# A change to a kernel

A Trainium2 kernel in Tile for eight cores. Each change is traced through the code before it is run; then its result is given, and at the end why.

## The inputs

From the reference program:

~~~python
D_MODEL = 1024
BATCH = 1
SEQ = 2048
DEPTH = 2
CHUNK = 64
N_MIXERS = 2
N_ATTN_LAYERS = (DEPTH + 1) // 2
N_RNN_LAYERS = DEPTH // 2
ATTN_HEADS = 16
ATTN_HEAD_DIM = D_MODEL // ATTN_HEADS
ATTN_WIDTH = ATTN_HEADS * ATTN_HEAD_DIM
Q_BLOCK = 128
RNN_WIDTH = D_MODEL
RNN_BLOCK_WIDTH = 256
RNN_BLOCKS = RNN_WIDTH // RNN_BLOCK_WIDTH
CONV_WIDTH = 4
LRU_C = 8.0
DEEPNORM_ALPHA = (2.0 * DEPTH) ** 0.25
DEEPNORM_BETA = (8.0 * DEPTH) ** -0.25
LN_EPS = 1e-5
kernel_name = "fox_rglru_deepnorm_hybrid"
_drawn_inputs = setup_float32
def setup_float32(seed: int = 0) -> dict:
    key = jax.random.key(0)
    ks = jax.random.split(key, 16)
    nA, nR = N_ATTN_LAYERS, N_RNN_LAYERS
    f32 = jnp.float32
    x = jax.random.normal(ks[0], (BATCH, SEQ, D_MODEL), f32)
    ln_g = 1.0 + 0.02 * jax.random.normal(ks[1], (DEPTH, D_MODEL), f32)
    ln_b = 0.02 * jax.random.normal(ks[2], (DEPTH, D_MODEL), f32)
    attn_w_in = jax.random.normal(ks[3], (nA, D_MODEL, 4 * ATTN_WIDTH + ATTN_HEADS), f32) * D_MODEL ** -0.5
    attn_b_f = jax.random.uniform(ks[4], (nA, ATTN_HEADS), f32, 1.0, 4.0)
    attn_w_out = jax.random.normal(ks[5], (nA, ATTN_WIDTH, D_MODEL), f32) * (ATTN_WIDTH ** -0.5 * DEEPNORM_BETA)
    rnn_w_in = jax.random.normal(ks[6], (nR, D_MODEL, 2 * RNN_WIDTH), f32) * D_MODEL ** -0.5
    rnn_conv_w = jax.random.normal(ks[7], (nR, CONV_WIDTH, RNN_WIDTH), f32) * CONV_WIDTH ** -0.5
    rnn_conv_b = 0.02 * jax.random.normal(ks[8], (nR, RNN_WIDTH), f32)
    rnn_w_a = jax.random.normal(ks[9], (nR, RNN_BLOCKS, RNN_BLOCK_WIDTH, RNN_BLOCK_WIDTH), f32) * RNN_BLOCK_WIDTH ** -0.5
    rnn_b_a = 0.02 * jax.random.normal(ks[10], (nR, RNN_WIDTH), f32)
    rnn_w_i = jax.random.normal(ks[11], (nR, RNN_BLOCKS, RNN_BLOCK_WIDTH, RNN_BLOCK_WIDTH), f32) * RNN_BLOCK_WIDTH ** -0.5
    rnn_b_i = 0.02 * jax.random.normal(ks[12], (nR, RNN_WIDTH), f32)
    a0 = jax.random.uniform(ks[13], (nR, RNN_WIDTH), f32, 0.9, 0.999)
    rnn_lambda = jnp.log(a0) - jnp.log1p(-a0)
    rnn_w_out = jax.random.normal(ks[14], (nR, RNN_WIDTH, D_MODEL), f32) * (RNN_WIDTH ** -0.5 * DEEPNORM_BETA)
    return {
        "x": x, "ln_g": ln_g, "ln_b": ln_b,
        "attn_w_in": attn_w_in, "attn_b_f": attn_b_f, "attn_w_out": attn_w_out,
        "rnn_w_in": rnn_w_in, "rnn_conv_w": rnn_conv_w, "rnn_conv_b": rnn_conv_b,
        "rnn_w_a": rnn_w_a, "rnn_b_a": rnn_b_a, "rnn_w_i": rnn_w_i, "rnn_b_i": rnn_b_i,
        "rnn_lambda": rnn_lambda, "rnn_w_out": rnn_w_out,
    }
def setup_float32(seed=0):
    import zlib
    import numpy as np
    out = dict(_drawn_inputs(seed))
    spreads = {}
    factors = {'rnn_conv_b': 5.87, 'rnn_b_a': 64.0, 'rnn_b_i': 55.859}
    for name, (base, spread) in spreads.items():
        noise = np.random.default_rng([zlib.crc32(name.encode()), seed]).standard_normal(out[name].shape)
        drawn = base * np.exp(spread * noise) if base else spread * noise
        out[name] = __import__('jax').numpy.asarray(drawn.astype(out[name].dtype))
    for name, factor in factors.items():
        out[name] = (out[name] * factor).astype(out[name].dtype)
    return out
def setup_inputs():
    return {k: jnp.asarray(v).astype(jnp.bfloat16) for k, v in setup_float32(0).items()}
~~~

## The kernel

This version passes the check below. Lines that stand in the diff are not repeated here, as marked.

~~~python
import concourse.bass as bass
from concourse import mybir
ACT = mybir.ActivationFunctionType
ALU = mybir.AluOpType
AX = mybir.AxisListType
F32 = mybir.dt.float32
BF = mybir.dt.bfloat16
# ... lines 8 to 13 stand in the diff
    nc = tc.nc
    pid = nc.partition_id()
    x = ins["x"][0]
    w_in = ins["attn_w_in"][0]
    out = outs[0][0]
    P = 128
    with (
        tc.sbuf_pool(name="const", bufs=1) as cp,
        tc.sbuf_pool(name="work", bufs=1) as wp,
        tc.sbuf_pool(name="pt", bufs=4) as ptp,
        tc.psum_pool(name="ps_s", bufs=3) as ps_s,
# ... lines 25 to 32 stand in the diff
                nc.sync.dma_start(out=xo[h][q * 64:(q + 1) * 64, :], in_=x[bass.ds(pid * 64 + p * 512, 64), :])
        wqk = cp.tile([P, 2, 8, P], BF, name="wqk")
        for c in range(2):
            nc.scalar.dma_start(
                out=wqk[:, c], in_=w_in[:, bass.ds(pid * P + c * 1024, P)].rearrange("(k p) e -> p k e", p=P))
        wvg = cp.tile([P, 8, 258], BF, name="wvg")
        for c in range(2):
            nc.scalar.dma_start(
                out=wvg[:, :, c * P:(c + 1) * P],
                in_=w_in[:, bass.ds(pid * P + (c + 2) * 1024, P)].rearrange("(k p) e -> p k e", p=P))
        nc.scalar.dma_start(out=wvg[:, :, 256:258],
                            in_=w_in[:, bass.ds(pid * 2 + 4096, 2)].rearrange("(k p) e -> p k e", p=P))
        bfb = cp.tile([P, 2], BF, name="bfb")
        nc.scalar.dma_start(out=bfb[:], in_=ins["attn_b_f"][0:1, bass.ds(pid * 2, 2)].partition_broadcast(P))
        ident = cp.tile([P, P], BF, name="ident")
# ... lines 48 to 93 stand in the diff
                nc.tensor.transpose(tp[:, k, :], xo[h][:, k * P:(k + 1) * P], ident[:])
            for q in range(2):
                (nc.vector.tensor_copy if q == 0 else nc.scalar.copy)(
                    out=xto[:, 2 * h + q], in_=tp[:, :, q * 64:(q + 1) * 64])
        xtb = [cp.tile([P, 2, 8, 512], BF, name=f"xt{p}") for p in range(2)]
        xt = [xtb[p // 2][:, p % 2] for p in range(4)]
        with tc.collective(replica_groups=GROUPS, shared_outs=[t[:] for t in xtb], sems=4, stream="x") as cc:
            for p in range(4):
                cc.remote_dma_broadcast_einops(xt[p], xto[:, p], remote_sem=cc.sems[p],
# ... lines 103 to 130 stand in the diff
        for i in range(4):
            later(wo2[:, i * 2:(i + 1) * 2], wo2v[:, i * 2:(i + 1) * 2])
# ... lines 133 to 138 stand in the diff
                pp = ps_m.tile([P, 512], F32, name="pp", tag="m")
                for k in range(8):
                    nc.tensor.matmul(pp[:], lhsT=wqk[:, i, k], rhs=xt[c][:, k], start=k == 0, stop=k == 7)
# ... lines 142 to 147 stand in the diff
                pp = ps_m.tile([P, 512], F32, name="pp", tag="m")
                for k in range(8):
                    nc.tensor.matmul(pp[:, 0:258], lhsT=xt[c][:, k, t * P:(t + 1) * P], rhs=wvg[:, k],
                                     start=k == 0, stop=k == 7)
# ... lines 152 to 157 stand in the diff
            nc.scalar.activation(az[:], az[:], ACT.Ln, bias=1.0)
            ls = wp.tile([P, 4, 2], F32, name="ls")
            nc.vector.scalar_tensor_tensor(ls[:], z[:], 0.0, az[:], ALU.min, ALU.subtract)
            hi = lspp[:, 0, c * 4:(c + 1) * 4]
            lo = lspp[:, 1, c * 4:(c + 1) * 4]
            nc.vector.tensor_copy(out=hi, in_=ls[:])
            nc.vector.tensor_tensor(lo, ls[:], hi, ALU.subtract)
            cps = ps_m.tile([P, 4, 2], F32, name="cps", tag="m")
            cflat = cps[:].rearrange("p a b -> p (a b)")
            mms = [(cflat, ut, hi.rearrange("p a b -> p (a b)")), (cflat, ut, lo.rearrange("p a b -> p (a b)"))]
            for t in range(4):
                for i in range(2):
                    for u in range(t):
                        mms.append((cps[:, t], ones, lspp[:, i, c * 4 + u]))
                    if c > 0:
                        mms.append((cps[:, t], ones, runp[:, c, i]))
            for i, (o, l, r) in enumerate(mms):
                nc.tensor.matmul(o, lhsT=l[:], rhs=r, start=i == 0, stop=i == len(mms) - 1, skip_group_check=True)
            if c < 3:
                nc.vector.tensor_reduce(run[c + 1][:], ls[:].rearrange("p a b -> p b a"), AX.X, ALU.add)
                if c > 0:
                    nc.vector.tensor_tensor(run[c + 1][:], run[c + 1][:], run[c][:], ALU.add)
                nc.vector.tensor_copy(out=runp[:, c + 1, 0], in_=run[c + 1][:])
                nc.vector.tensor_tensor(runp[:, c + 1, 1], run[c + 1][:], runp[:, c + 1, 0], ALU.subtract)
            cum = wp.tile([P, 4, 2], F32, name="cum")
            nc.vector.tensor_copy(out=cum[:], in_=cps[:])
            r1 = wp.tile([P, 4, 2], F32, name="r1")
            cview = csrc[:].rearrange("p t (h b j) -> p t h b j", h=2, b=2)
            for piece in range(3):
                src = cum if piece == 0 else r1
                for h in range(2):
                    nc.vector.tensor_copy(out=cview[:, :, 1 - h, 0, piece], in_=src[:, :, h])
                    nc.vector.tensor_copy(out=cview[:, :, 1 - h, 1, piece], in_=src[:, :, h])
                if piece < 2:
                    for h in range(2):
                        nc.vector.tensor_tensor(r1[:, :, h], src[:, :, h], cview[:, :, 1 - h, 0, piece], ALU.subtract)
            ctp = ps_m.tile([P, 4, P], BF, name="ctp", tag="m")
            for t in range(4):
                nc.tensor.transpose(ctp[:, t], csrc[:, t], ident[:])
            cf = ctp[:].rearrange("p a b -> p (a b)")
            for h in range(2):
# ... lines 199 to 212 stand in the diff
                i0 = max(0, j - 4 * c)
                q0, w = c * 512 + i0 * P, 512 - i0 * P
                s = ps_s.tile([P, 512], F32, name="s", tag="s")
                nc.tensor.matmul(s[:, 0:w], lhsT=kh[h][:, j * P:(j + 1) * P], rhs=qh[h][:, q0:q0 + w],
                                 start=True, stop=True)
                pt = ptp.tile([P, 512], BF, name="pt", tag="pt")
                nc.scalar.activation(pt[:, 0:w], s[:, 0:w], ACT.Exp)
                if j >= 4 * c:
                    nc.gpsimd.affine_select(out=pt[:, 0:P], in_=pt[:, 0:P], pattern=[[1, P]], compare_op=ALU.is_ge,
                                            fill=0.0, base=0, channel_multiplier=-1)
                for i in range(i0, 4):
                    nc.tensor.matmul(po[:, i], lhsT=pt[:, (i - i0) * P:(i - i0 + 1) * P], rhs=vaug[:, j, h],
                                     start=n == 0, stop=j == 4 * c + 3 and i == 3, skip_group_check=True)
# ... lines 226 to 404 stand in the diff
~~~

## The check

Each version is built for the chip and then run in the instruction-level simulator with its race detector on. The run must end, and the outputs must be finite and agree with the reference within bounds. A version can fail by a data race, a semaphore race, a deadlock, NaN or inf, wrong values, a read of memory that it has not written, or a refusal by the build. The simulator fills memory that was never written with NaN and refuses most reads of bytes that still belong to an earlier tile. Tile gives a tile its slot at its first write; tiles of one tag take their slots in the order in which the code first writes them, while other ready work may be reordered; a deadlock over slots is found when the kernel is built.

## Change 1, to the kernel above

~~~diff
--- before.py
+++ after.py
@@ -8,6 +8,7 @@
 GROUPS = [list(range(8))]
 ALPHA = 4.0 ** 0.25
 EPS = 1e-5
+SAFE = 4900.0
 def input_shard_spec():
     return {}
 def kernel(tc, ins, outs):
@@ -25,8 +26,8 @@
         tc.psum_pool(name="ps_o", bufs=2) as ps_o,
         tc.psum_pool(name="ps_m", bufs=3) as ps_m,
     ):
-        og = cp.tile([P, 16, P], BF, name="og")
-        xo = [og[:, h * 8:(h + 1) * 8].rearrange("p a b -> p (a b)") for h in range(2)]
+        blk = pid & 3
+        xo = [cp.tile([P, 1024], BF, name=f"xo{h}") for h in range(2)]
         for h in range(2):
             for q in range(2):
                 p = 2 * h + q
@@ -48,46 +49,7 @@
         nc.gpsimd.memset(ident[:], 0.0)
         nc.gpsimd.affine_select(out=ident[:], in_=ident[:], pattern=[[-1, P]], compare_op=ALU.not_equal,
                                 fill=1.0, base=0, channel_multiplier=1)
-        ones = cp.tile([P, P], BF, name="ones")
-        nc.gpsimd.memset(ones[:], 1.0)
-        ut = cp.tile([P, P], BF, name="ut")
-        nc.gpsimd.affine_select(out=ut[:], in_=ones[:], pattern=[[1, P]], compare_op=ALU.is_ge,
-                                fill=0.0, base=0, channel_multiplier=-1)
-        qh = [cp.tile([P, 2048], BF, name=f"qh{h}") for h in range(2)]
-        kh = [cp.tile([P, 2048], BF, name=f"kh{h}") for h in range(2)]
-        for h in range(2):
-            b = 64 * (1 - h)
-            nc.vector.memset(qh[h][b:b + 64, :], 0.0)
-            nc.vector.memset(kh[h][b:b + 64, :], 0.0)
-            nc.vector.memset(kh[h][b:b + 3, :], 1.0)
-            nc.vector.memset(qh[h][b + 32:b + 35, :], -1.0)
-        vaug = cp.tile([P, 16, 2, 65], BF, name="vaug")
-        nc.gpsimd.memset(vaug[:, :, :, 64:65], 1.0)
-        gate = cp.tile([P, 16, P], BF, name="gate")
-        csrc = cp.tile([P, 4, P], BF, name="csrc")
-        nc.gpsimd.memset(csrc[:], 0.0)
-        vrows = cp.tile([80, P], BF, name="vrows")
-        for i, (name, l) in enumerate((("rnn_conv_b", 0), ("rnn_b_a", 0), ("rnn_b_i", 0), ("rnn_lambda", 0),
-                                       ("ln_g", 0), ("ln_b", 0))):
-            nc.sync.dma_start(out=vrows[i * 8:(i + 1) * 8, :], in_=ins[name][l].rearrange("(c p) -> c p", p=P))
-        nc.sync.dma_start(out=vrows[48:80, :], in_=ins["rnn_conv_w"][0].rearrange("t (c p) -> (t c) p", p=P))
-        pvp = ps_m.tile([P, 80], BF, name="pvp", tag="m")
-        nc.tensor.transpose(pvp[:], vrows[:], ident[0:80, 0:80])
-        pv = cp.tile([P, 10, 8], F32, name="pv")
-        nc.vector.tensor_copy(out=pv[:].rearrange("p a b -> p (a b)"), in_=pvp[:])
-        CB, BA, BI, LAM, G1, B1, CW = 0, 1, 2, 3, 4, 5, 6
-        hb = cp.tile([P, 2, 8], F32, name="hb")
-        nc.vector.tensor_scalar(hb[:], pv[:, BA:BI + 1, :], 0.5, None, ALU.mult)
-        spt = cp.tile([P, 3, 8], F32, name="spt")
-        nc.scalar.activation(spt[:, 0], pv[:, LAM], ACT.Abs)
-        nc.scalar.activation(spt[:, 1], spt[:, 0], ACT.Exp, scale=-1.0)
-        nc.scalar.activation(spt[:, 1], spt[:, 1], ACT.Ln, bias=1.0)
-        nc.vector.tensor_scalar(spt[:, 2], pv[:, LAM], 0.0, 4.0, ALU.min, ALU.mult)
-        sp4 = cp.tile([P, 8], F32, name="sp4")
-        nc.vector.scalar_tensor_tensor(sp4[:], spt[:, 1], -4.0, spt[:, 2], ALU.mult, ALU.add)
-        nhalf = cp.tile([P, 1], F32, name="nhalf")
-        nc.gpsimd.memset(nhalf[:], -0.5)
-        xto = wp.tile([P, 4, 8, 64], BF, name="xto", tag="la")
+        xto = wp.tile([P, 4, 8, 64], BF, name="xto", tag="xd")
         for h in range(2):
             tp = ps_m.tile([P, 8, P], BF, name="tp", tag="m")
             for k in range(8):
@@ -103,28 +65,79 @@
                                                repeat="R p k s -> S p k (R s)")
                 cc.wait_inc(cc.sems[p], 16, acquire=[xt[p]])
         sent_x = cc.last_trigger
+        ones = cp.tile([P, P], BF, name="ones")
+        nc.gpsimd.memset(ones[:], 1.0)
+        ut = cp.tile([P, P], BF, name="ut")
+        nc.gpsimd.affine_select(out=ut[:], in_=ones[:], pattern=[[1, P]], compare_op=ALU.is_ge,
+                                fill=0.0, base=0, channel_multiplier=-1)
+        blk2 = cp.tile([P, 2], BF, name="blk2")
+        nc.gpsimd.memset(blk2[:], 0.0)
+        for h in range(2):
+            nc.gpsimd.memset(blk2[h * 64:(h + 1) * 64, h:h + 1], 1.0)
+        qh = [cp.tile([P, 2048], BF, name=f"qh{h}") for h in range(2)]
+        kh = [cp.tile([P, 2048], BF, name=f"kh{h}") for h in range(2)]
+        for h in range(2):
+            b = 64 * (1 - h)
+            nc.gpsimd.memset(qh[h][b:b + 64, :], 0.0)
+            nc.vector.memset(kh[h][b:b + 64, :], 0.0)
+            nc.vector.memset(kh[h][b:b + 3, :], 1.0)
+            nc.gpsimd.memset(qh[h][b + 32:b + 35, :], -1.0)
+        vaug = cp.tile([P, 16, 2, 65], BF, name="vaug")
+        nc.gpsimd.memset(vaug[:, :, :, 64:65], 1.0)
+        gate = cp.tile([P, 16, P], BF, name="gate")
+        og = cp.tile([P, 16, P], BF, name="og")
+        csrc = cp.tile([P, 4, P], BF, name="csrc")
+        nc.gpsimd.memset(csrc[:], 0.0)
+        vrows = cp.tile([32, P], BF, name="vrows")
+        for i, name in enumerate(("rnn_conv_b", "rnn_b_a", "rnn_b_i", "rnn_lambda")):
+            nc.sync.dma_start(out=vrows[i * 2:(i + 1) * 2, :],
+                              in_=ins[name][0, bass.ds(blk * 256, 256)].rearrange("(c p) -> c p", p=P))
+        for t in range(4):
+            nc.sync.dma_start(out=vrows[8 + 2 * t:10 + 2 * t, :],
+                              in_=ins["rnn_conv_w"][0, t, bass.ds(blk * 256, 256)].rearrange("(c p) -> c p", p=P))
+        for i, name in enumerate(("ln_g", "ln_b")):
+            nc.sync.dma_start(out=vrows[16 + i * 8:24 + i * 8, :], in_=ins[name][0].rearrange("(c p) -> c p", p=P))
+        pvp = ps_m.tile([P, 32], BF, name="pvp", tag="m")
+        nc.tensor.transpose(pvp[:], vrows[:], ident[0:32, 0:32])
+        pv = cp.tile([P, 32], F32, name="pv")
+        nc.vector.tensor_copy(out=pv[:], in_=pvp[:])
+        cb, cw, g1, b1 = pv[:, 0:2], pv[:, 8:16], pv[:, 16:24], pv[:, 24:32]
+        hb = cp.tile([P, 4], F32, name="hb")
+        nc.vector.tensor_scalar(hb[:], pv[:, 2:6], 0.5, None, ALU.mult)
+        spt = cp.tile([P, 3, 2], F32, name="spt")
+        nc.scalar.activation(spt[:, 0], pv[:, 6:8], ACT.Abs)
+        nc.scalar.activation(spt[:, 1], spt[:, 0], ACT.Exp, scale=-1.0)
+        nc.scalar.activation(spt[:, 1], spt[:, 1], ACT.Ln, bias=1.0)
+        nc.vector.tensor_scalar(spt[:, 2], pv[:, 6:8], 0.0, 4.0, ALU.min, ALU.mult)
+        sp4 = cp.tile([P, 3, 2], F32, name="sp4")
+        nc.vector.scalar_tensor_tensor(sp4[:, 0], spt[:, 1], -4.0, spt[:, 2], ALU.mult, ALU.add)
+        nc.vector.tensor_scalar(sp4[:, 1], sp4[:, 0], -1.0, None, ALU.mult)
+        nc.vector.tensor_scalar(sp4[:, 2], sp4[:, 0], 2.0, None, ALU.mult)
+        diag = cp.tile([P, 8, P], BF, name="diag")
+        for i in range(8):
+            nc.gpsimd.tensor_scalar(diag[:, i], ident[:], cw[:, i:i + 1], None, ALU.mult)
+        nhalf = cp.tile([P, 1], F32, name="nhalf")
+        nc.gpsimd.memset(nhalf[:], -0.5)
         def later(out, in_, eng=nc.sync):
             d = eng.dma_start(out=out, in_=in_)
             tc.add_manual_dep(d.ins, sent_x.ins.name,
                               mybir.DependencyInfo(mybir.DependencyClass.Sync, mybir.DependencyReason.DATA),
                               reason="x first")
         wo1 = cp.tile([P, 8, 1024], BF, name="wo1")
-        wr = cp.tile([P, 8, 2048], BF, name="wr")
-        wa = cp.tile([P, 8, 256], BF, name="wa")
-        wi = cp.tile([P, 8, 256], BF, name="wi")
+        wr = cp.tile([P, 8, 512], BF, name="wr")
+        wa = cp.tile([P, 2, 256], BF, name="wa")
+        wi = cp.tile([P, 2, 256], BF, name="wi")
         wo2 = cp.tile([P, 8, 1024], BF, name="wo2")
         gb = cp.tile([P, 4, 1024], BF, name="gb")
-        xres = [cp.tile([P, 1024], BF, name=f"xres{g}") for g in range(2)]
         wo1v = ins["attn_w_out"][0].rearrange("(k p) e -> p k e", p=P)
         wo2v = ins["rnn_w_out"][0].rearrange("(k p) e -> p k e", p=P)
         for i in range(4):
             later(wo1[:, i * 2:(i + 1) * 2], wo1v[:, i * 2:(i + 1) * 2])
-        for g in range(2):
-            later(xres[g][:], x[bass.ds(pid * P + g * 1024, P), :])
-        for i in range(8):
-            later(wr[:, i], ins["rnn_w_in"][0, i * 128:(i + 1) * 128])
-        later(wa[:], ins["rnn_w_a"][0].rearrange("n (k p) d -> p (n k) d", p=P))
-        later(wi[:], ins["rnn_w_i"][0].rearrange("n (k p) d -> p (n k) d", p=P))
+        for i in range(2):
+            later(wr[:, :, i * 256:(i + 1) * 256],
+                  ins["rnn_w_in"][0, :, bass.ds(blk * 256 + i * 1024, 256)].rearrange("(k p) e -> p k e", p=P))
+        for t, name in ((wa, "rnn_w_a"), (wi, "rnn_w_i")):
+            later(t[:], ins[name][0, bass.ds(blk, 1)].rearrange("n (k p) d -> p (n k) d", p=P))
         for l in range(2):
             later(gb[:, 2 * l], ins["ln_g"][l:l + 1, :].partition_broadcast(P))
             later(gb[:, 2 * l + 1], ins["ln_b"][l:l + 1, :].partition_broadcast(P))
@@ -133,6 +146,7 @@
         lspp = cp.tile([P, 2, 16, 2], BF, name="lspp")
         run = [cp.tile([P, 2], F32, name=f"run{c}") for c in range(4)]
         runp = cp.tile([P, 4, 2, 2], BF, name="runp")
+        mxc = cp.tile([P, 2, 4], F32, name="mxc")
         def project(c):
             s0 = c * 512
             for i, dst in ((0, qh), (1, kh)):
@@ -142,6 +156,17 @@
                 sc = 0.125 if i == 0 else 1.0
                 nc.vector.tensor_scalar(dst[0][0:64, s0:s0 + 512], pp[0:64, :], sc, None, ALU.mult)
                 nc.scalar.mul(dst[1][64:128, s0:s0 + 512], pp[64:128, :], sc)
+            sq = wp.tile([P, 2, 512], BF, name="sq")
+            for i, t in ((0, qh), (1, kh)):
+                for h in range(2):
+                    r = t[h][h * 64:(h + 1) * 64, s0:s0 + 512]
+                    nc.gpsimd.tensor_tensor(sq[h * 64:(h + 1) * 64, i], r, r, ALU.mult)
+            nps = ps_m.tile([P, 2, 4, 2], F32, name="nps", tag="m")
+            for i in range(2):
+                for t in range(4):
+                    nc.tensor.matmul(nps[:, i, t], lhsT=sq[:, i, t * P:(t + 1) * P], rhs=blk2[:],
+                                     start=i + t == 0, stop=i == 1 and t == 3, skip_group_check=True)
+            nc.vector.tensor_reduce(mxc[:, :, c], nps[:].rearrange("p a b c -> p a (b c)"), AX.X, ALU.max)
             z = wp.tile([P, 4, 2], F32, name="z")
             for t in range(4):
                 st = c * 4 + t
@@ -152,6 +177,12 @@
                 nc.vector.tensor_copy(out=vaug[:, st, :, 0:64], in_=pp[:, 0:128].rearrange("p (h d) -> p h d", h=2))
                 nc.scalar.copy(out=gate[:, st], in_=pp[:, 128:256])
                 nc.vector.tensor_tensor(z[:, t], pp[:, 256:258], bfb[:], ALU.add)
+            gsl = gate[:, c * 4:(c + 1) * 4].rearrange("p a b -> p (a b)")
+            th = wp.tile([P, 512], F32, name="th")
+            nc.scalar.activation(th[:], gsl, ACT.Exp, scale=-1.0)
+            nc.vector.tensor_scalar(th[:], th[:], 3e38, 1.0, ALU.min, ALU.add)
+            nc.vector.reciprocal(th[:], th[:])
+            nc.vector.tensor_tensor(gsl, gsl, th[:], ALU.mult)
             az = wp.tile([P, 4, 2], F32, name="az")
             nc.scalar.activation(az[:], z[:], ACT.Abs)
             nc.scalar.activation(az[:], az[:], ACT.Exp, scale=-1.0)
@@ -199,14 +230,7 @@
                 b = 64 * (1 - h)
                 nc.vector.tensor_copy(out=qh[h][b:b + 3, s0:s0 + 512], in_=cf[b:b + 3, :])
                 nc.vector.tensor_copy(out=kh[h][b + 32:b + 35, s0:s0 + 512], in_=cf[b + 32:b + 35, :])
-        sg = gate
-        def silu_gate(c):
-            gsl = gate[:, c * 4:(c + 1) * 4].rearrange("p a b -> p (a b)")
-            th = wp.tile([P, 512], BF, name="th")
-            nc.scalar.activation(th[:], gsl, ACT.Tanh, scale=0.5)
-            nc.vector.scalar_tensor_tensor(sg[:, c * 4:(c + 1) * 4].rearrange("p a b -> p (a b)"),
-                                           th[:], 1.0, gsl, ALU.add, ALU.mult)
-        def attend(c, h):
+        def attend(c, h, keep=None):
             po = ps_o.tile([P, 4, 65], F32, name="po", tag="o")
             n = 0
             for j in range(4 * c + 4):
@@ -226,179 +250,251 @@
                     n += 1
             rd = wp.tile([P, 4, 1], F32, name="rd")
             nc.vector.reciprocal(rd[:], po[:, :, 64:65])
-            nc.vector.tensor_scalar(rd[:], rd[:], 0.5, None, ALU.mult)
+            ogv = og[:, c * 4:(c + 1) * 4, h * 64:(h + 1) * 64]
+            dst = ogv if keep is None else wp.tile([P, 4, 64], BF, name="ot")[:]
             for i in range(4):
-                nc.vector.scalar_tensor_tensor(og[:, c * 4 + i, h * 64:(h + 1) * 64], po[:, i, 0:64], rd[:, i],
-                                               sg[:, c * 4 + i, h * 64:(h + 1) * 64], ALU.mult, ALU.mult)
-        halo = cp.tile([P, 2, 9, 24], BF, name="halo")
-        nc.gpsimd.memset(halo[:, 0, 0], 0.0)
-        ends = cp.tile([P, 2, 9, 16], F32, name="ends")
-        nc.gpsimd.memset(ends[:], 0.0)
-        pre = cp.tile([P, 2, 8, 9], F32, name="pre")
+                nc.vector.scalar_tensor_tensor(dst[:, i], po[:, i, 0:64], rd[:, i],
+                                               gate[:, c * 4 + i, h * 64:(h + 1) * 64], ALU.mult, ALU.mult)
+            if keep is not None:
+                nc.vector.copy_predicated(ogv, keep[:].unsqueeze(2).to_broadcast([P, 4, 64]), dst)
+        def check_range():
+            mx = cp.tile([P, 2], F32, name="mx")
+            nc.vector.tensor_reduce(mx[:], mxc[:], AX.X, ALU.max)
+            mx1 = cp.tile([1, 2], F32, name="mx1")
+            nc.gpsimd.tensor_reduce(mx1[:], mx[:], AX.C, ALU.max)
+            pr = cp.tile([1, 1], F32, name="pr")
+            nc.vector.tensor_tensor(pr[:], mx1[:, 0:1], mx1[:, 1:2], ALU.mult)
+            safe = cp.tile([1, 1], mybir.dt.int32, name="safe")
+            nc.vector.tensor_scalar(safe[:], pr[:], SAFE, None, ALU.is_le)
+            safeb = cp.tile([1, 1], BF, name="safeb")
+            nc.vector.tensor_scalar(safeb[:], pr[:], SAFE, None, ALU.is_le)
+            bp = ps_m.tile([P, 1], F32, name="bp", tag="m")
+            nc.tensor.matmul(bp[:], lhsT=ones[0:1, :], rhs=safeb[:], start=True, stop=True)
+            keep = cp.tile([P, 4], mybir.dt.int32, name="keep")
+            nc.vector.tensor_copy(out=keep[:], in_=bp[:].to_broadcast([P, 4]))
+            return safe, keep
+        def attend_max(h, qt):
+            nch = qt // 4 + 1
+            wid = [min(512, (qt + 1) * P - kc * 512) for kc in range(nch)]
+            m = wp.tile([P, 4], F32, name="m")
+            def scores(kc):
+                s = ps_s.tile([P, 512], F32, name="s", tag="s")
+                nc.tensor.matmul(s[:, 0:wid[kc]], lhsT=qh[h][:, qt * P:(qt + 1) * P],
+                                 rhs=kh[h][:, kc * 512:kc * 512 + wid[kc]], start=True, stop=True)
+                return s
+            for kc in range(nch):
+                s, w = scores(kc), wid[kc]
+                if kc == nch - 1:
+                    sm = wp.tile([P, 512], F32, name="th")
+                    nc.vector.tensor_copy(out=sm[:, 0:w], in_=s[:, 0:w])
+                    nc.gpsimd.affine_select(out=sm[:, w - P:w], in_=sm[:, w - P:w], pattern=[[-1, P]],
+                                            compare_op=ALU.is_ge, fill=-3e38, base=0, channel_multiplier=1)
+                    s = sm
+                nc.vector.tensor_reduce(m[:, kc:kc + 1], s[:, 0:w], AX.X, ALU.max)
+            nm = wp.tile([P, 1], F32, name="nm")
+            nc.vector.tensor_reduce(nm[:], m[:, 0:nch], AX.X, ALU.max)
+            nc.vector.tensor_scalar(nm[:], nm[:], -1.0, None, ALU.mult)
+            po = ps_o.tile([P, 4, 65], F32, name="po", tag="o")
+            for kc in range(nch):
+                s, w = scores(kc), wid[kc]
+                pq = ptp.tile([P, 512], BF, name="pt", tag="pt")
+                nc.scalar.activation(pq[:, 0:w], s[:, 0:w], ACT.Exp, bias=nm[:])
+                if kc == nch - 1:
+                    nc.gpsimd.affine_select(out=pq[:, w - P:w], in_=pq[:, w - P:w], pattern=[[-1, P]],
+                                            compare_op=ALU.is_ge, fill=0.0, base=0, channel_multiplier=1)
+                tpq = ps_m.tile([P, 4, P], BF, name="tpq", tag="m")
+                for i in range(w // P):
+                    nc.tensor.transpose(tpq[:, i], pq[:, i * P:(i + 1) * P], ident[:])
+                pqt = ptp.tile([P, 4, P], BF, name="pt", tag="pt")
+                nc.vector.tensor_copy(out=pqt[:, 0:w // P], in_=tpq[:, 0:w // P])
+                for i in range(w // P):
+                    nc.tensor.matmul(po[:, 0], lhsT=pqt[:, i], rhs=vaug[:, kc * 4 + i, h],
+                                     start=kc + i == 0, stop=kc * 4 + i == qt)
+            rd = wp.tile([P, 1], F32, name="rdm")
+            nc.vector.reciprocal(rd[:], po[:, 0, 64:65])
+            nc.vector.scalar_tensor_tensor(og[:, qt, h * 64:(h + 1) * 64], po[:, 0, 0:64], rd[:],
+                                           gate[:, qt, h * 64:(h + 1) * 64], ALU.mult, ALU.mult)
+        halo = cp.tile([P, 20, 6], BF, name="halo")
+        nc.gpsimd.memset(halo[:, 0:4], 0.0)
+        full = cp.tile([P, 20, 2], F32, name="full")
+        nc.gpsimd.memset(full[:, 0:4], 0.0)
+        ends = [cp.tile([P, 8, 2, 2], F32, name=f"ends{g}") for g in range(2)]
         og_all = [cp.tile([P, 8, P], BF, name=f"oga{g}") for g in range(2)]
         every = [xtb[g][:].rearrange("p a b c -> p (a b c)").rearrange("p (r d) -> p r d", r=8) for g in range(2)]
+        x1r = [xtb[g][:, 0].rearrange("p k (r s) -> p (k r s)", r=8).rearrange("p (r k s) -> p r k s", r=8, k=8)
+               for g in range(2)]
+        def gather(g, out_, in_, sem_pat, **kw):
+            with tc.collective(replica_groups=GROUPS, shared_outs=[out_], sems=1, stream=f"o{g}") as cc:
+                cc.remote_dma_broadcast_einops(out_, in_, remote_sem=cc.sems[0], **{sem_pat[0]: sem_pat[1]}, **kw)
+                cc.wait_inc(cc.sems[0], 16, acquire=[out_])
         def exchange_o(g):
-            ogt = wp.tile([P, 8, P], BF, name="ogt")
-            tp = ps_m.tile([P, 8, P], BF, name="tp", tag="m")
+            pool, tag = ((ps_m, "m"), (ps_o, "o"))[g]
+            ogt = wp.tile([P, 8, 2, 64], BF, name=f"ogt{g}")
+            tp = pool.tile([P, 8, P], BF, name="tp", tag=tag)
             for r in range(8):
                 nc.tensor.transpose(tp[:, r], og[:, g * 8 + r], ident[:])
-            nc.vector.tensor_copy(out=ogt[:], in_=tp[:])
-            with tc.collective(replica_groups=GROUPS, shared_outs=[og_all[g][:]], sems=1, stream=f"o{g}") as cc:
-                cc.remote_dma_broadcast_einops(og_all[g][:].rearrange("p r c -> p (r c)"),
-                                               ogt[:].rearrange("p r c -> p (r c)"),
-                                               remote_sem=cc.sems[0], rearrange="R p (S c) -> S p (R c)")
-                cc.wait_inc(cc.sems[0], 16, acquire=[og_all[g][:]])
-        def norm_stats(t):
-            st = wp.tile([P, 2, 6], F32, name="st")
+            for q in range(2):
+                nc.vector.tensor_copy(out=ogt[:, :, q],
+                                      in_=tp[:, q * 4:(q + 1) * 4].rearrange("p a (b s) -> p (a b) s", s=64))
+            gather(g, og_all[g][:].rearrange("p r c -> p (r c)"), ogt[:].rearrange("p r q s -> p (r q s)"),
+                   ("rearrange", "R p (S c) -> S p (R c)"))
+        def norm_stats(t, g):
+            st = wp.tile([P, 2, 6], F32, name=f"st{g}")
             for i in range(2):
                 nc.vector.bn_stats(st[:, i], t[:, i * 512:(i + 1) * 512])
-            mv = wp.tile([P, 2], F32, name="mv")
+            mv = wp.tile([P, 2], F32, name=f"mv{g}")
             nc.vector.bn_aggr(mv[:], st[:])
-            rs = wp.tile([P, 1], F32, name="rs")
+            rs = wp.tile([P, 1], F32, name=f"rs{g}")
             nc.vector.tensor_scalar(rs[:], mv[:, 1:2], EPS, None, ALU.add)
             nc.gpsimd.tensor_tensor(rs[:], rs[:], nhalf[:], ALU.pow)
             return mv, rs
         def layer2(g):
-            t1 = wp.tile([P, 1024], F32, name="t1", tag="t")
+            pool, tag = ((ps_m, "m"), (ps_s, "s"))[g]
+            def bank(name, shape=(P, 512), dt=F32):
+                return pool.tile(list(shape), dt, name=name, tag=tag)
+            if g == 0:
+                fA, fB, fC, fD = (wp.tile([P, 2, 512], F32, name=f"f{i}")[:] for i in range(4))
+            else:
+                fA, fB, fC, fD = (t[:].bitcast(F32).rearrange("p (c s) -> p c s", c=2) for t in (*qh, *kh))
+            t1 = wp.tile([P, 1024], F32, name=f"t1{g}", tag=f"t{g}")
             for i in range(2):
-                ph = ps_m.tile([P, 512], F32, name="ph", tag="m")
+                ph = bank("ph")
                 for k in range(8):
                     nc.tensor.matmul(ph[:], lhsT=og_all[g][:, k], rhs=wo1[:, k, i * 512:(i + 1) * 512],
                                      start=k == 0, stop=k == 7)
-                nc.vector.scalar_tensor_tensor(t1[:, i * 512:(i + 1) * 512], xres[g][:, i * 512:(i + 1) * 512], ALPHA,
+                nc.vector.scalar_tensor_tensor(t1[:, i * 512:(i + 1) * 512], xo[g][:, i * 512:(i + 1) * 512], ALPHA,
                                                ph[:], ALU.mult, ALU.add)
-            mv, rs = norm_stats(t1)
-            xh = wp.tile([P, 1024], BF, name="xh", tag="xh")
+            mv, rs = norm_stats(t1, g)
+            xh = wp.tile([P, 1024], BF, name=f"xh{g}")
             nc.vector.tensor_scalar(xh[:], t1[:], mv[:, 0:1], rs[:], ALU.subtract, ALU.mult)
-            tp = ps_m.tile([P, 8, P], BF, name="tp", tag="m")
+            tp = bank("tp", (P, 8, P), BF)
             for k in range(8):
                 nc.tensor.transpose(tp[:, k], xh[:, k * P:(k + 1) * P], ident[:])
-            x1t = wp.tile([P, 8, P], BF, name="x1t")
+            xd = wp.tile([P, 2, 4, 8, 64], BF, name="xd", tag="xd")
             for k in range(8):
+                src = tp[:, k].rearrange("p (h s) -> p h s", h=2)
                 if k % 2:
-                    nc.scalar.activation(x1t[:, k], tp[:, k], ACT.Identity, bias=pv[:, B1, k:k + 1],
-                                         scale=pv[:, G1, k:k + 1])
+                    nc.scalar.activation(xd[:, :, 0, k], src, ACT.Identity, bias=b1[:, k:k + 1], scale=g1[:, k:k + 1])
                 else:
-                    nc.vector.tensor_scalar(x1t[:, k], tp[:, k], pv[:, G1, k:k + 1], pv[:, B1, k:k + 1],
-                                            ALU.mult, ALU.add)
-            x1 = wp.tile([P, 1024], BF, name="x1")
+                    nc.vector.tensor_scalar(xd[:, :, 0, k], src, g1[:, k:k + 1], b1[:, k:k + 1], ALU.mult, ALU.add)
+            for n in range(1, 4):
+                nc.vector.tensor_copy(out=xd[:, :, n], in_=xd[:, :, 0])
+            gather(g, x1r[g].rearrange("p r k s -> p r (k s)"), xd[:].rearrange("p h n k s -> p (h n) (k s)"),
+                   ("rearrange", "R p S c -> S p R c"))
+            x1 = wp.tile([P, 1024], BF, name=f"x1{g}")
             nc.vector.tensor_tensor(x1[:], xh[:], gb[:, 0], ALU.mult)
             nc.vector.tensor_tensor(x1[:], x1[:], gb[:, 1], ALU.add)
-            u = wp.tile([P, 8, 3 + P], BF, name="u")
-            ut3 = wp.tile([P, 8, 3], BF, name="ut3")
-            gs = wp.tile([P, 8, P], BF, name="gs")
-            def inproj(half):
-                pu = ps_m.tile([P, 4, P], F32, name="pu", tag="m")
-                for c in range(4):
-                    ct = half * 4 + c
-                    for k in range(8):
-                        nc.tensor.matmul(pu[:, c], lhsT=wr[:, k, ct * P:(ct + 1) * P], rhs=x1t[:, k],
-                                         start=k == 0, stop=k == 7)
+            u = wp.tile([P, 2, 3 + 512], BF, name=f"u{g}")
+            ut3 = wp.tile([P, 2, 3], BF, name=f"ut3{g}")
+            gs = wp.tile([P, 2, 512], BF, name=f"gs{g}")
+            def inproj(ct):
+                pu = bank("pu")
+                for k in range(8):
+                    nc.tensor.matmul(pu[:], lhsT=wr[:, k, ct * P:(ct + 1) * P], rhs=x1r[g][:, :, k],
+                                     start=k == 0, stop=k == 7)
                 return pu
-            for half in range(2):
-                pu = inproj(half)
-                nc.vector.tensor_copy(out=ut3[:, half * 4:half * 4 + 4], in_=pu[:, :, P - 3:P])
-                nc.scalar.copy(out=u[:, half * 4:half * 4 + 4, 3:], in_=pu[:])
-            with tc.collective(replica_groups=GROUPS, shared_outs=[halo[:, g, 1:9]], sems=1, stream=f"o{g}") as cc:
-                cc.remote_dma_broadcast_einops(halo[:, g, 1:9], ut3[:].rearrange("p c t -> p (c t)"),
-                                               remote_sem=cc.sems[0], repeat="R p c -> S p R c")
-                cc.wait_inc(cc.sems[0], 16, acquire=[halo[:, g, 1:9]])
-            for half in range(2):
-                pg = inproj(2 + half)
-                pgf = pg[:].rearrange("p a b -> p (a b)")
-                th = wp.tile([P, 512], BF, name="th2")
-                nc.scalar.activation(th[:], pgf, ACT.Tanh, scale=0.5)
-                nc.vector.scalar_tensor_tensor(gs[:, half * 4:half * 4 + 4].rearrange("p a b -> p (a b)"),
-                                               th[:], 1.0, pgf, ALU.add, ALU.mult)
-            if g == 0:
-                nc.vector.tensor_copy(out=halo[:, 1, 0], in_=halo[:, 0, 8])
+            for ct in range(2):
+                pu = inproj(ct)
+                nc.vector.tensor_copy(out=ut3[:, ct], in_=pu[:, 509:512])
+                nc.scalar.copy(out=u[:, ct, 3:], in_=pu[:])
+            gather(g, halo[:, 4 + 8 * g:12 + 8 * g], ut3[:].rearrange("p c t -> p (c t)"),
+                   ("repeat", "R p c -> S p R c"))
+            for ct in range(2):
+                pg = inproj(2 + ct)
+                th = wp.tile([P, 512], BF, name=f"th{g}")
+                nc.scalar.activation(th[:], pg[:], ACT.Tanh, scale=0.5)
+                nc.vector.scalar_tensor_tensor(gs[:, ct], th[:], 1.0, pg[:], ALU.add, ALU.mult)
             nc.vector.tensor_copy(out=u[:, :, 0:3],
-                                  in_=halo[:, g, bass.ds(pid, 1), :].rearrange("p o (c t) -> p (o c) t", t=3))
-            uc = wp.tile([P, 8, P], F32, name="uc")
-            ucb = wp.tile([P, 8, P], BF, name="ucb")
-            for ct in range(8):
-                nc.vector.tensor_scalar(uc[:, ct], u[:, ct, 0:P], pv[:, CW, ct:ct + 1], pv[:, CB, ct:ct + 1],
-                                        ALU.mult, ALU.add)
-                for t in range(1, 4):
-                    nc.vector.scalar_tensor_tensor(uc[:, ct], u[:, ct, t:t + P], pv[:, CW + t, ct:ct + 1], uc[:, ct],
-                                                   ALU.mult, ALU.add)
-            nc.gpsimd.tensor_copy(out=ucb[:], in_=uc[:])
-            tr = wp.tile([P, 8, P], F32, name="tr")
-            ti = wp.tile([P, 8, P], BF, name="ti")
-            for half in range(2):
-                for i, w in ((0, wa), (1, wi)):
-                    pr = ps_m.tile([P, 4, P], F32, name="pr", tag="m")
-                    for c in range(4):
-                        ct = half * 4 + c
-                        n = ct // 2
-                        for k in range(2):
-                            nc.tensor.matmul(pr[:, c], lhsT=w[:, 2 * n + k, (ct % 2) * P:(ct % 2 + 1) * P],
-                                             rhs=ucb[:, 2 * n + k], start=k == 0, stop=k == 1)
-                        nc.scalar.activation((tr, ti)[i][:, ct], pr[:, c], ACT.Tanh, bias=hb[:, i, ct:ct + 1], scale=0.5)
-            la = wp.tile([P, 8, P], F32, name="la", tag="la")
-            nc.vector.scalar_tensor_tensor(la[:], tr[:], 1.0, sp4[:].unsqueeze(2).to_broadcast([P, 8, P]),
-                                           ALU.add, ALU.mult)
-            a = wp.tile([P, 8, P], F32, name="a")
-            nc.scalar.activation(a[:], la[:], ACT.Exp)
-            myend = wp.tile([P, 2, 8], F32, name="myend")
-            nc.vector.tensor_reduce(myend[:, 0], la[:], AX.X, ALU.add)
+                                  in_=halo[:, bass.ds(pid + 8 * g, 1), :].rearrange("p o (c t) -> p (o c) t", t=3))
+            uc = wp.tile([P, 2, 512], BF, name=f"uc{g}")
+            for ct in range(2):
+                pc = bank("pc")
+                for t in range(4):
+                    nc.tensor.matmul(pc[:], lhsT=diag[:, 2 * t + ct], rhs=u[:, ct, t:t + 512], start=t == 0, stop=t == 3)
+                if ct:
+                    nc.scalar.activation(uc[:, ct], pc[:], ACT.Identity, bias=cb[:, ct:ct + 1])
+                else:
+                    nc.vector.tensor_scalar(uc[:, ct], pc[:], cb[:, ct:ct + 1], None, ALU.add)
+            tr, ti = fA, wp.tile([P, 2, 512], BF, name=f"ti{g}", tag=f"ti{g}")
+            for i, w in ((0, wa), (1, wi)):
+                for ct in range(2):
+                    pr = bank("pr")
+                    for k in range(2):
+                        nc.tensor.matmul(pr[:], lhsT=w[:, k, ct * P:(ct + 1) * P], rhs=uc[:, k],
+                                         start=k == 0, stop=k == 1)
+                    nc.scalar.activation((tr, ti)[i][:, ct], pr[:], ACT.Tanh,
+                                         bias=hb[:, 2 * i + ct:2 * i + ct + 1], scale=0.5)
+            a, tl, a2 = fB, fC, fD
+            for ct in range(2):
+                for dst, f, i in ((tl, ACT.Tanh, 1), (a2, ACT.Exp, 2), (a, ACT.Exp, 0)):
+                    c1 = sp4[:, i, ct:ct + 1]
+                    nc.scalar.activation(dst[:, ct], tr[:, ct], f, bias=c1, scale=c1)
+                nc.vector.scalar_tensor_tensor(a2[:, ct], a2[:, ct], 1.0, tl[:, ct], ALU.add, ALU.mult)
+            nc.scalar.activation(a2, a2, ACT.Sqrt, scale=0.25)
+            myend = wp.tile([P, 2, 2], F32, name=f"myend{g}")
+            nc.vector.tensor_reduce(myend[:, 0], tr, AX.X, ALU.add)
+            nc.vector.scalar_tensor_tensor(myend[:, 0], myend[:, 0], 512.0, sp4[:, 0], ALU.add, ALU.mult)
             nc.scalar.activation(myend[:, 0], myend[:, 0], ACT.Exp)
-            tl = tr
-            nc.scalar.activation(tl[:], la[:], ACT.Tanh, scale=-1.0)
-            nc.vector.tensor_tensor(la[:], a[:], a[:], ALU.mult)
-            a2 = tr
-            nc.vector.scalar_tensor_tensor(a2[:], la[:], 1.0, tl[:], ALU.add, ALU.mult)
-            nc.scalar.activation(a2[:], a2[:], ACT.Sqrt, scale=0.25)
-            bt = uc
-            nc.vector.scalar_tensor_tensor(bt[:], ti[:], 1.0, uc[:], ALU.add, ALU.mult)
-            nc.vector.tensor_tensor(bt[:], bt[:], a2[:], ALU.mult)
-            hl = la
-            for ct in range(8):
+            bt = fC
+            nc.vector.scalar_tensor_tensor(bt, ti[:], 1.0, uc[:], ALU.add, ALU.mult)
+            hl = fA
+            for ct in range(2):
+                nc.vector.tensor_tensor(bt[:, ct], bt[:, ct], a2[:, ct], ALU.mult)
                 nc.vector.tensor_tensor_scan(hl[:, ct], a[:, ct], bt[:, ct], 0.0, ALU.mult, ALU.add)
-            nc.vector.tensor_copy(out=myend[:, 1], in_=hl[:, :, P - 1])
-            with tc.collective(replica_groups=GROUPS, shared_outs=[ends[:, g, 1:9]], sems=1, stream=f"o{g}") as cc:
-                cc.remote_dma_broadcast_einops(ends[:, g, 1:9], myend[:].rearrange("p a c -> p (a c)"),
-                                               remote_sem=cc.sems[0], repeat="R p c -> S p R c")
-                cc.wait_inc(cc.sems[0], 16, acquire=[ends[:, g, 1:9]])
-            if g == 1:
-                nc.vector.tensor_copy(out=ends[:, 1, 0, 8:16], in_=pre[:, 0, :, 8])
-            ev = ends[:, g].rearrange("p r (a c) -> p a c r", a=2)
-            ec = wp.tile([P, 2, 8, 9], F32, name="ec")
-            nc.vector.tensor_copy(out=ec[:], in_=ev)
-            nc.vector.tensor_tensor_scan(pre[:, g].rearrange("p c r -> p (c r)"),
-                                         ec[:, 0].rearrange("p c r -> p (c r)"),
-                                         ec[:, 1].rearrange("p c r -> p (c r)"), 0.0, ALU.mult, ALU.add)
-            cin = wp.tile([P, 8], F32, name="cin")
-            nc.vector.tensor_copy(out=cin[:], in_=pre[:, g, :, bass.ds(pid, 1)].rearrange("p c o -> p (c o)"))
-            y = wp.tile([P, 8, P], BF, name="y", tag="xh")
-            for ct in range(8):
+            nc.vector.tensor_copy(out=myend[:, 1], in_=hl[:, :, 511])
+            gather(g, ends[g][:].rearrange("p r a c -> p r (a c)"), myend[:].rearrange("p a c -> p (a c)"),
+                   ("repeat", "R p c -> S p R c"))
+            for q in range(2):
+                s0 = 4 + 8 * g + 4 * q
+                nc.vector.tensor_tensor(full[:, s0:s0 + 4], ends[g][:, 4 * q:4 * q + 4, 0], full[:, s0 - 4:s0], ALU.mult)
+                nc.vector.tensor_tensor(full[:, s0:s0 + 4], full[:, s0:s0 + 4], ends[g][:, 4 * q:4 * q + 4, 1], ALU.add)
+            cin = wp.tile([P, 2], F32, name=f"cin{g}")
+            nc.vector.tensor_copy(out=cin[:], in_=full[:, bass.ds(pid + 8 * g, 1), :].rearrange("p o c -> p (o c)"))
+            y = wp.tile([P, 8, 2, 64], BF, name=f"y{g}")
+            for ct in range(2):
                 nc.vector.tensor_tensor_scan(hl[:, ct], a[:, ct], bt[:, ct], cin[:, ct:ct + 1], ALU.mult, ALU.add)
-            nc.vector.scalar_tensor_tensor(y[:], hl[:], 0.5, gs[:], ALU.mult, ALU.mult)
-            t2 = wp.tile([P, 1024], F32, name="t2", tag="t")
+                nc.vector.scalar_tensor_tensor(y[:, :, ct], hl[:, ct].rearrange("p (r s) -> p r s", s=64), 0.5,
+                                               gs[:, ct].rearrange("p (r s) -> p r s", s=64), ALU.mult, ALU.mult)
+            ya = wp.tile([P, 2, 4, 2, 64], BF, name=f"ya{g}")
+            gather(g, ya[:].rearrange("p h n c s -> p (h n c s)"), y[:].rearrange("p r c s -> p (r c s)"),
+                   ("rearrange", "R p (S c) -> S p (R c)"))
+            t2 = wp.tile([P, 1024], F32, name=f"t2{g}", tag=f"t{g}")
             for i in range(2):
-                ph = ps_m.tile([P, 512], F32, name="ph", tag="m")
+                ph = bank("ph")
                 for k in range(8):
-                    nc.tensor.matmul(ph[:], lhsT=y[:, k], rhs=wo2[:, k, i * 512:(i + 1) * 512],
+                    nc.tensor.matmul(ph[:], lhsT=ya[:, :, k // 2, k % 2], rhs=wo2[:, k, i * 512:(i + 1) * 512],
                                      start=k == 0, stop=k == 7)
                 nc.vector.scalar_tensor_tensor(t2[:, i * 512:(i + 1) * 512], x1[:, i * 512:(i + 1) * 512], ALPHA,
                                                ph[:], ALU.mult, ALU.add)
-            mv, rs = norm_stats(t2)
+            mv, rs = norm_stats(t2, g)
             nc.vector.scalar_tensor_tensor(t2[:], t2[:], mv[:, 0:1], gb[:, 2], ALU.subtract, ALU.mult)
-            ob = wp.tile([P, 1024], BF, name="ob", tag="xh")
+            ob = wp.tile([P, 1024], BF, name=f"ob{g}", tag=f"ti{g}")
             nc.vector.scalar_tensor_tensor(ob[:], t2[:], rs[:], gb[:, 3], ALU.mult, ALU.add)
-            with tc.collective(replica_groups=GROUPS, shared_outs=[every[g]], sems=1, stream=f"o{g}") as cc:
-                cc.remote_dma_broadcast_einops(every[g], ob[:], remote_sem=cc.sems[0], repeat="R p c -> S p R c")
-                cc.wait_inc(cc.sems[0], 16, acquire=[every[g]])
-            nc.sync.dma_start(out=out[g * 1024:(g + 1) * 1024, :].rearrange("(r p) d -> p r d", p=P), in_=every[g])
-        for c in range(4):
-            project(c)
-            if c == 3:
-                for i in range(4):
-                    silu_gate(i)
-        for c in range(4):
+            gather(g, every[g], ob[:], ("repeat", "R p c -> S p R c"))
+            for q in range(2):
+                t0 = g * 1024 + q * 512
+                nc.sync.dma_start(out=out[t0:t0 + 512, :].rearrange("(r s) d -> s r d", s=64),
+                                  in_=every[g][q * 64:(q + 1) * 64])
+        project(0)
+        project(1)
+        for h in range(2):
+            attend(0, h)
+        project(2)
+        for h in range(2):
+            attend(1, h)
+        project(3)
+        safe, keep = check_range()
+        flag = nc.values_load(safe[:], engines=[mybir.EngineType.PE, mybir.EngineType.Activation,
+                                                mybir.EngineType.DVE, mybir.EngineType.Pool],
+                              min_val=0, max_val=1)
+        with tc.If(flag == 0):
             for h in range(2):
-                attend(c, h)
-            if c % 2:
-                exchange_o(c // 2)
-        for g in range(2):
-            layer2(g)
+                for qt in range(16):
+                    attend_max(h, qt)
+        exchange_o(0)
+        for c in (2, 3):
+            for h in range(2):
+                attend(c, h, keep)
+        layer2(0)
+        exchange_o(1)
+        layer2(1)
~~~

### Trace

1. The hunks in diff order.
 - Constants: `SAFE = 4900.0`.
 - Loads: `xo` leaves `og` and gets two `cp` tiles; `blk = pid & 3` is new.
 - Setup moves below the x exchange. `xto` takes tag `xd`. `vrows` shrinks to [32,P], and `blk2`, `diag` and a three-row `sp4` are new.
 - Weights: `wr`, `wa` and `wi` shrink to one channel block, and `xres` goes.
 - `project`: `sq`, `nps` (tag `m`) and `mxc` are new, and the gate becomes exact SiLU in `th`.
 - Attention: `attend` gains `keep`; `check_range` and `attend_max` are new.
 - Layer 2: `halo`, `full`, `ends`, `x1r`, `gather`, `exchange_o` and `layer2` are rewritten, with most `wp` names now doubled by `{g}`.
 - The driver interleaves phases and adds `tc.If`.

2. Parameter rows. `vrows` rows 0-7 are conv_b, b_a, b_i and lambda, two each. Rows 8+2t..9+2t are conv_w, 16-23 are ln_g and 24-31 are ln_b. All 32 are written before the transpose. `hb=pv[:,2:6]` indexed `2*i+ct` hits b_a, then b_i. `cw[:, 2t+ct]` matches `diag[:, 2*t+ct]`. Indices close.

3. Does `exchange_o` send the right tokens? `xo[g]` holds rows pid*64 of chunks 2g and 2g+1. Receiver S=5 needs tokens 320..383 of each chunk, which is tile a=2, half b=1. `"p a (b s) -> p (a b) s"` puts them at index 2*2+1=5. S=0 gives a=0,b=0 and S=7 gives a=3,b=1. The residual rows `xo[g]` have the same q,s order, so this closes.

4. The x1 gather. Slot S=(h n) carries half h, so cores 0-3 get chunk 2g and cores 4-7 get chunk 2g+1, each with block n=pid&3. `xd[:, :, 0]` is written for all k and copied to n=1..3, so all eight slots are written. `x1r` is 8*8*64=4096 elements, exactly `xtb[g][:,0]`. Could a peer overwrite `xtb[1]` while `project(3)` reads it? The collective names in `shared_outs` the part that it writes, `xtb[1][:, 0]`, and its ready signals are what peers wait for; `project(3)` reads `xtb[1][:, 1]`. The peers' g=1 data also needs this core's `exchange_o(1)`, which follows in data the attends that use chunk 3. This closes.

5. Halo and carry. Slots 0-3 are zero, and core R writes slot 4+8g+R. Core 0 at g=0 reads slot 0. Core 6 reads slot 6, which is core 2. Core 1 at g=1 reads slot 9, which is core 5 of g=0. `full[s0:s0+4]` uses `full[s0-4:s0]`: s0=4 reads the zeros, s0=8 reads 4..7, and s0=16 reads 12..15. Written first each time.

6. Recurrence values. `tl`=tanh(-la) and `a2`=exp(2la), so (a2+1)*tl=1-exp(2la), which is not negative. Sqrt with scale 0.25 gives half the root, and (ti+1) supplies the other factor of two. `myend`=(sum+512)*sp4 is the sum of la. `hl=fA` overwrites `tr` only after that reduction in code order. For g=1, `fA..fD` are `qh`,`kh` viewed as F32, 1024 words each; the last attend reads precede them in the code, and the tile history orders the write after those reads. This closes.

7. `keep`. `og[:, 8:16]` is written only by `copy_predicated` when the branch is skipped. Would unwritten bytes show? q is scaled by 0.125, so its squared norm is near 1, and k's is near 64. The product of maxima is a few hundred, under 4900, so `safe`=1, every mask lane is set and all bytes are written. `bp`, one row by one column, broadcasts that 1 to all 128 partitions.

8. PSUM and engine legality. `nps` has a start flag only on its first matmul in the bank. Later columns find clear bits and overwrite, as the Trainium skill's PSUM page describes. `sq`, the `pq` select and `sm` on GpSimd are all in SBUF. The tags m (3), s (3) and o (2) make 8 banks, and `tp` of [P,8,P] BF is 2048 bytes, one bank.

9. `ya` ordering in the product. `ya[:, :, k//2, k%2]` is [P,2,64], tokens h*64+s, channels k*128+p. This agrees with `wo2[:, k]`. `y[:, r]` goes to the owner of positions r*64. Closes.

10. Space, as `wp` grew with doubled names. Constants in bytes, small tiles rounded to 32:
 - xo 4096, wqk 4096, wvg 4128, bfb 32, ident 256: 12608.
 - xt 32768: 45376. ones, ut, blk2 544: 45920. qh, kh 16384: 62304.
 - vaug 4160, gate 4096, og 4096, csrc 1024: 75680.
 - vrows 256, pv 128, hb, spt, sp4, nhalf 128, diag 2048: 78240.
 - wo1 16384, wr 8192, wa and wi 2048, wo2 16384, gb 8192: 129440.
 - lspp, run, runp, mxc 320; range tiles 192; halo 256, full 160, ends 256; og_all 4096: 134720.

11. `wp`, bufs=1, a slot per name or tag:
 - xd 8192, sq 2048, th 2048, z/az/ls/cum/r1 160, rd 32, ot 512, m/nm/rdm 96: 13088.
 - ogt 4096, st/mv/rs 256, f0-f3 16384, t0/t1 8192: 42016.
 - xh 4096, x1 4096, u 4160, ut3 64, gs 4096, th0/th1 2048: 60576.
 - uc 4096, ti 4096, myend and cin 128, y 4096, ya 4096: 77088.
 `pt` is 4*1024=4096. Total 134720+77088+4096=215904.

12. Against the limit. The Trainium skill's SBUF page gives 224 KiB less 16 KiB of descriptor scratch, about 208 KiB, which is 212992 bytes. The sum is about 3,000 bytes over. Can slots be shared to close that? Each pool stays open for the whole kernel and the `{g}` names are distinct tags, so no pool's bytes are reused and no `{g}` tile of one half shares a slot with the other half's. Does the earlier version fit by the same count? Its `wr` 32768, `wa`/`wi` 8192 and `xres` 4096 raise constants to about 164800, but single-copy `wp` is near 39500; with `pt` about 208400, under the limit. The method agrees with the passing code.

13. Weighing. Indices, values and exchanges close. The one finding is the space total, met at build before any run. It is narrow, and the page says "≈", so some doubt stays. The forecast is a refusal for lack of SBUF space. If it did fit, the riskiest access would be the remote write to `x1r`, closed by `shared_outs`.

Verdict before the run: the build refuses it (chance of passing: 40 in 100).

### Result

The version was refused by the build.

~~~text
AssertionError: matmul: the stationary operand (lhsT) lowers to [[1024, 128], [512, 2], [1, 64]], which must be a [K, M] pattern with exactly one free dimension (got 3 dims including the partition dim); slice or rearrange lhsT so its free dims merge (the compiler back end: "RHS AP can only have one free dimension")
~~~

## Trying a fix

The message says that a stationary operand has three dims: 128 partitions of row 1024, then [512, 2] and [1, 64], where one free dim is required. In `layer2` the tile `ya` is [P, 2, 4, 2, 64], so a row has 2*4*2*64 = 1024 elements and one step of h is 4*2*64 = 512. `lhsT=ya[:, :, k // 2, k % 2]` keeps h and s, 448 elements apart after each 64, which cannot merge. That new line set it off. The gather places senders R = (h n) in that order, and a destination ordered (n c h s) would leave R without a single step. This repair therefore puts each k's 128 tokens side by side on the receiver. `gs` holds 2*512 = 1024 BF elements and its last use is in `y`, so it can take the reordered copy without more space. The other printed `lhsT` operands have one free dim.

~~~diff
--- before.py
+++ after.py
@@ -459,9 +459,13 @@
             gather(g, ya[:].rearrange("p h n c s -> p (h n c s)"), y[:].rearrange("p r c s -> p (r c s)"),
                    ("rearrange", "R p (S c) -> S p (R c)"))
+            yk = gs[:].rearrange("p a b -> p (a b)").rearrange("p (k h s) -> p k h s", h=2, s=64)
+            for h in range(2):
+                nc.vector.tensor_copy(out=yk[:, :, h], in_=ya[:, h].rearrange("p n c s -> p (n c) s"))
             t2 = wp.tile([P, 1024], F32, name=f"t2{g}", tag=f"t{g}")
             for i in range(2):
                 ph = bank("ph")
                 for k in range(8):
-                    nc.tensor.matmul(ph[:], lhsT=ya[:, :, k // 2, k % 2], rhs=wo2[:, k, i * 512:(i + 1) * 512],
+                    nc.tensor.matmul(ph[:], lhsT=gs[:, k // 4, (k % 4) * P:(k % 4 + 1) * P],
+                                     rhs=wo2[:, k, i * 512:(i + 1) * 512],
                                      start=k == 0, stop=k == 7)
                 nc.vector.scalar_tensor_tensor(t2[:, i * 512:(i + 1) * 512], x1[:, i * 512:(i + 1) * 512], ALPHA,
~~~

Each `lhsT` is now 128 adjacent elements, k*128 + h*64 + s, the order of channels and tokens that `wo2[:, k]` and `x1` need. The copies read `ya` after its acquire and overwrite `gs` after `y` has read it. No tile is added. The main risk is what tracing stopped short of: the space total of step 12, about 3,000 bytes over by that count, is tested only later, and races in the new exchanges are untested too. Chance of passing: 45 in 100.

The patched version was refused by the build.

~~~text
ValueError: Not enough space for pool "pt" with 4 kb per partition, max_allocated=0 in MemoryType.SB. There was 1 kb per partition left
Pool allocated at kernel.py:24
~~~

### A second try, on top of the first

The first fault is gone, and the space shortage that it hid, found in steps 10 to 12 of the trace, now shows. Pool "pt" needs 4 kb per partition and 1 kb was left. That is 4 tiles of 512 BF, 4096 bytes, against about 212,800 - 134720 - 77088, about 1,000 bytes, so about 3,100 are missing. The change gave most tiles of `layer2` a name per g, and it gave `y` a slot of its own, where the earlier code had `tag="xh"` on both `xh` and `y`. That is the line to mend. `xh` is last read by the transposes and by the first `x1` product, and `y` is first written after the recurrence. Both are 1024 BF elements, 2048 bytes. One tag per g frees 2*2048 = 4096 bytes and keeps the two halves of the sequence apart. No buffer that peers write into moves into a shared slot.

~~~diff
--- before.py
+++ after.py
@@ -366,5 +366,5 @@
                                                ph[:], ALU.mult, ALU.add)
             mv, rs = norm_stats(t1, g)
-            xh = wp.tile([P, 1024], BF, name=f"xh{g}")
+            xh = wp.tile([P, 1024], BF, name=f"xh{g}", tag=f"xh{g}")
             nc.vector.tensor_scalar(xh[:], t1[:], mv[:, 0:1], rs[:], ALU.subtract, ALU.mult)
             tp = bank("tp", (P, 8, P), BF)
@@ -451,5 +451,5 @@
             cin = wp.tile([P, 2], F32, name=f"cin{g}")
             nc.vector.tensor_copy(out=cin[:], in_=full[:, bass.ds(pid + 8 * g, 1), :].rearrange("p o c -> p (o c)"))
-            y = wp.tile([P, 8, 2, 64], BF, name=f"y{g}")
+            y = wp.tile([P, 8, 2, 64], BF, name=f"y{g}", tag=f"xh{g}")
             for ct in range(2):
                 nc.vector.tensor_tensor_scan(hl[:, ct], a[:, ct], bt[:, ct], cin[:, ct:ct + 1], ALU.mult, ALU.add)
~~~

The total becomes 215904 - 4096 = 211808 bytes, about 1,000 under the limit of about 212,800, and the message's 1 kb agrees with this count. In each `layer2(g)` the slot goes from `xh` to `y` once, and neither the transposes nor the first `x1` product, which read `xh`, depend on `y`, so no cycle over slots arises. The remaining risk lies in what has never run: the five gathers on each stream, the branch, and the remote writes into `xtb`. A race or wrong values could still show there. Chance of passing: 66 in 100.

The patched version passed the check.

The run confirms that both refusals are gone and the check passes; the patched version was not run on a chip. The patch cures both faults, keeps the change's parts and adds two copies per half before the output projection. Two 64-column matmuls into the halves of `ph` might replace those copies, untested. The second forecast's "the five gathers on each stream" is false: each stream carries six (`og_all`, `x1r`, `halo`, `ends`, `ya`, `every`).

## Why change 1 failed

The first rule comes from the message: a stationary operand must be a `[K, M]` pattern with exactly one free dimension. The version before had `lhsT=y[:, k]`, a contiguous run of 128, so this product met the rule.

The second rule is that all open SBUF pools together must fit in a partition. Single-copy `wp` tiles and shared tags kept the earlier version within it.

On a chip. The build refuses this version, so no program exists and nothing reaches a chip.

The trace in hindsight. The forecast of a refusal was right, and its cause, step 12's space sum, was a real fault but the second one met. Step 9 came upon the operand that was refused first and wrote "`ya[:, :, k//2, k%2]` is [P,2,64]", then "Closes"; that verdict is false, for the step checked which tokens and channels the slice holds, not whether the two free dimensions merge. Step 13's forecast of "a refusal for lack of SBUF space" named the second refusal and not the one reported: the build refuses the operand before it comes to space.

Steps 10 to 12 recount to 134720+77088+4096 = 215904, about 3,000 above the limit of about 212,800, and the run after the first try bears the sum out. Step 12's rough figures for the earlier version are about 1,000 bytes low: the same count gives 165344 of constants, 40032 of `wp` and 209472 in all, still under the limit. Step 4 rests partly on unprinted behaviour of `tc.collective`; the patched version passed with those exchanges unchanged.

To carry over. When a change slices a multi-dimensional tile into `lhsT`, write out the steps and counts of every free dimension and check that they merge into one free dimension with a single step, not merely that the element count is 128. A refusal at one line can hide a shortage of space that is tested only later, so a space sum over the limit still has to be mended.
